# A change to a kernel

A Trainium2 kernel in raw Bass. Each change is traced through the code before it is run; then its result is given, and at the end why.

## The inputs

From the reference program:

~~~python
D_MODEL = 1024
BATCH = 1
SEQ = 1024
DEPTH = 1
N_MIXERS = 3
PLE_DIM = 256
EPS = 1e-6
ATTN_HEADS = 16
ATTN_KV_HEADS = 4
ATTN_HEAD_DIM = 64
WINDOW = 128
ATTN_BLOCK = 128
CONV_WIDTH = 31
SSM_EXPAND = 2
SSM_D_INNER = SSM_EXPAND * D_MODEL
SSM_HEAD_DIM = 64
SSM_HEADS = SSM_D_INNER // SSM_HEAD_DIM
SSM_GROUPS = 8
SSM_STATE = 128
SSM_CONV = 4
SSM_CHUNK = 128
MLP_HIDDEN = 4 * D_MODEL
kernel_name = "hybrid_swa_conformer_ssd_trunk"
~~~

The reference program's inputs, by name, type and shape:

~~~text
x: float32 [1, 1024, 1024]
p: float32 [1, 1, 1024, 256]
mix_norm_g: float32 [1, 1024]
mlp_norm_g: float32 [1, 1024]
ple_norm_g: float32 [1, 1024]
a_wqkv: float32 [1, 1024, 1536]
a_q_norm_g: float32 [1, 64]
a_k_norm_g: float32 [1, 64]
a_sinks: float32 [1, 16]
a_wo: float32 [1, 1024, 1024]
b_w_pw1: float32 [0, 1024, 2048]
b_b_pw1: float32 [0, 2048]
b_w_dw: float32 [0, 31, 1024]
b_b_dw: float32 [0, 1024]
b_ln_g: float32 [0, 1024]
b_ln_b: float32 [0, 1024]
b_w_pw2: float32 [0, 1024, 1024]
b_b_pw2: float32 [0, 1024]
c_w_in: float32 [0, 1024, 6176]
c_w_conv: float32 [0, 4, 4096]
c_b_conv: float32 [0, 4096]
c_dt_bias: float32 [0, 32]
c_A_log: float32 [0, 32]
c_D: float32 [0, 32]
c_norm_g: float32 [0, 2048]
c_w_out: float32 [0, 2048, 1024]
m_w1: float32 [1, 1024, 4096]
m_w2: float32 [1, 4096, 1024]
ple_w_proj: float32 [1, 256, 1024]
ple_w_gate: float32 [1, 1024, 1024]
~~~

## The kernel

This version passes the check below. Parts that the changes do not touch are left out, as marked.

~~~python
from contextlib import ExitStack
import concourse.bass as bass
from concourse import mybir
F32 = mybir.dt.float32
F32R = mybir.dt.float32r
U32 = mybir.dt.uint32
ALU = mybir.AluOpType
ACT = mybir.ActivationFunctionType
AX = mybir.AxisListType
P = 128
BANK = 512
EPS = 1e-6
# ... lines 13 to 29 left out
def trunk_layer(nc, x, x_first, x_turned, p_turned, mlp_g, ple_g, wqkv, sinks, wo, w1, w2, w_proj, w_gate, out):
    T, D = x.shape
    H = sinks.shape[0]
    HD = wo.shape[0] // H
    QKV = wqkv.shape[1]
    KV = (QKV // HD - H) // 2
    G = H // KV
# ... lines 37 to 43 left out
    assert (KT, NB, G, KV, HD, NG, PT, NC) == (8, 8, 4, 4, 64, 8, 2, 2)
# ... lines 45 to 52 left out
    with ExitStack() as ctx:
# ... lines 54 to 85 left out
        nmax = sb("nmax", [P, 2, G], F32)
        rmax = sb("rmax", [P, 2, G], F32)
        denom = sb("denom", [P, 2, G], F32)
        rden = sb("rden", [P, 2, G], F32)
# ... lines 90 to 102 left out
        probs = sb("probs", [P, 2, G, P + 2], F32, in_a)
# ... lines 104 to 319 left out
        rden_ready = sem("rden_ready")
        probs_ready = sem("probs_ready")
# ... lines 322 to 581 left out
            for s in range(NB * NC):
                c, b = piece_of(s)
                for i, (_, cols) in enumerate(last_pieces if s == NB * NC - 1 else ((0, slice(0, BANK)),)):
                    sp.wait_ge(out_ready, s + 1 + i)
                    there = slice(c * BANK + cols.start, c * BANK + cols.stop)
                    sp.dma_start(out[b * P:(b + 1) * P, there], RES[:, b, there]).then_inc(out_done, 16)
            sp.wait_ge(out_done, 16 * (NB * NC + 1))
        @block.gpsimd
        def _(pool):
            pool.memset(half[:], -0.5).then_inc(half_ready, 1)
            pool.memset(ident[:], 0.0).then_inc(ident_ready, 1)
            pool.wait_ge(ident_ready, 1)
            pool.affine_select(out=ident[:], in_=ident[:], compare_op=ALU.not_equal, fill=1.0,
                               base=0, pattern=[[-1, P]], channel_multiplier=1).then_inc(ident_ready, 1)
            pool.wait_ge(half_ready, 1)
            def row_norm(squares, var_sem, rstd_sem, b):
                stand(pool, squares, b + 1)
                pool.tensor_scalar(row_var[:], row_ssq[:], 1.0 / D, EPS, ALU.mult, ALU.add).then_inc(var_sem, 1)
                pool.wait_ge(var_sem, b + 1)
                pool.tensor_tensor(row_rstd[:], row_var[:], half[:, 0:1], ALU.pow).then_inc(rstd_sem, 1)
            def x_norm(b):
                stand(pool, x_squared, b + 1)
                pool.tensor_scalar(row_var[:], row_ssq[:], 1.0 / D, EPS, ALU.mult, ALU.add).then_inc(x_var, 1)
                pool.wait_ge(x_var, b + 1)
                pool.tensor_tensor(row_rstd[:], row_var[:], half[:, 0:1], ALU.pow).then_inc(x_rstd, 1)
                pool.tensor_scalar(row_eps[:], row_var[:], EPS, 1.0, ALU.mult, ALU.mult).then_inc(x_eps, 1)
                stand(pool, x_eps, b + 1)
            def scale_x(b):
                pool.wait_ge(xt_in, 16 * b + 16)
                pool.tensor_tensor(xt, xt, mix_col.unsqueeze(2).to_broadcast([P, KT, P]),
                                   ALU.mult).then_inc(x_scaled, 1)
            def head_norm(X, b):
                stand(pool, summed[X], b + 1)
                pool.tensor_scalar(var[X][:], ssq[X][:], 1.0 / HD, row_eps[:], ALU.mult, ALU.add).then_inc(var_ready[X], 1)
                pool.wait_ge(var_ready[X], b + 1)
                pool.tensor_tensor(rstd[X][:], var[X][:], half[:, 0:NH[X]], ALU.pow).then_inc(rstd_ready[X], 1)
            pool.memset(kT[:].bitcast(F32), 0.0).then_inc(zeros_ready, 1)
            pool.memset(vprev[:], 0.0).then_inc(zeros_ready, 1)
            pool.memset(current[:], 1.0).then_inc(current_ready, 1)
            pool.wait_ge(current_ready, 1)
            pool.affine_select(out=current[:], in_=current[:], compare_op=ALU.is_ge, fill=0.0,
                               base=0, pattern=[[-1, P]], channel_multiplier=1).then_inc(current_ready, 1)
            pool.iota(dist[:], pattern=[[-1, 2 * P]], base=P, channel_multiplier=1,
                      allow_small_or_imprecise_dtypes=True).then_inc(dist_step, 1)
            pool.wait_ge(dist_step, 1)
            pool.affine_select(out=dist[:], in_=dist[:], compare_op=ALU.is_ge, fill=0.0,
                               base=P, pattern=[[-1, 2 * P]], channel_multiplier=1).then_inc(dist_step, 1)
            pool.wait_ge(dist_step, 2)
            pool.affine_select(out=dist[:], in_=dist[:], compare_op=ALU.is_ge, fill=0.0,
                               base=-1, pattern=[[1, 2 * P]], channel_multiplier=-1).then_inc(dist_step, 1)
            pool.wait_ge(dist_step, 3)
            pool.tensor_tensor(dist[:, 0:P], dist[:, 0:P], dist[:, P:2 * P], ALU.add).then_inc(dist_step, 1)
            pool.wait_ge(dist_step, 4)
            pool.affine_select(out=dist[:, P:2 * P], in_=dist[:, P:2 * P], compare_op=ALU.is_ge, fill=-1e3 * MASKED,
                               base=0, pattern=[[-1, P]], channel_multiplier=1).then_inc(dist_step, 1)
            pool.wait_ge(dist_step, 5)
            def bias_of(h, cols, ready):
                slope = 2.0 ** (-8.0 * (h + 1) / H)
                pool.tensor_scalar(bias[:, h, :], dist[:, cols], -slope, 1.0, ALU.mult, ALU.mult).then_inc(ready, 1)
            for h in range(H):
                if h == 11:
                    x_norm(0)
                    head_norm("k", 0)
                if h == 14:
                    head_norm("q0", 0)
                bias_of(h, slice(P, 2 * P), bias_first)
            def copy(to, what):
                return pool.tensor_scalar(to, what.bitcast(F32), 1.0, 1.0, ALU.mult, ALU.mult)
            def dv_hi_part(b):
                stand(pool, v_diffed, b + 1)
                if not (isinstance(b, int) and b == 0):
                    stand(pool, pv_done, 4 * b)
                copy(vz[:, 0, :, HI, :], by_head(vprev)).then_inc(dv_moved, 1)
            def keep_v(b):
                stand(pool, v_ready, 2 * b + 2)
                copy(vprev[:], vnext[:]).then_inc(dv_moved, 1)
            def mask_probs(t):
                stand(pool, pT_hi, t + 1)
                pool.affine_select(out=pT[:, HI, 0, :], in_=pT[:, HI, 1, :].bitcast(F32), compare_op=ALU.is_gt, fill=0.0,
                                   base=0, pattern=[[0, G], [-1, P]], channel_multiplier=1).then_inc(pT_masked, 1)
# ... lines 662 to 667 stand in the diff
                    stand(pool, exps_done, t - 1)
# ... lines 669 to 675 stand in the diff
                    x_norm(n + 1)
                    if not (isinstance(n, int) and n == NB - 2):
# ... lines 678 to 683 stand in the diff
                    keep_v(n)
# ... lines 685 to 693 stand in the diff
            place_sinks(0, 0)
            place_sinks(0, 1)
            head_norm("q8", 0)
            for j in range(GROUPS):
                pool.wait_ge(biased, G * (j + 1))
                for r in range(G):
# ... lines 700 to 717 stand in the diff
                body(n)
            body(NB - 1, last=True)
            mask_probs(NB * GROUPS - 1)
            with pool.Fori(0, NB) as b:
                row_norm(h_squared, h_var, h_rstd, b)
            with pool.Fori(NB, 2 * NB) as b:
                row_norm(h_squared, h_var, h_rstd, b)
        @block.scalar
        def _(act):
            def hi_unit(u, kind, k, free=()):
                for s, v in free:
                    wait(act, s, v)
                if isinstance(u, int) and u < U_W1:
                    act.wait_ge(wqkv_in(u)[0], 16 * (u // 10 + 1))
                    raw = raw_wqkv(u)
                else:
                    act.wait_ge(ring_in[k % 2], (u - (U_W1 + k % 2)) * 8 + 32)
                    raw = ring[:, k % 2, :]
                dst = split_to(kind, k, HI)
                nc.scalar.activation(dst, shaped(raw, dst), ACT.Copy).then_inc(w_hi, 1)
            def wo_hi_unit(k):
                act.wait_ge(projected["q8"], NB)
                act.wait_ge(wb_in[k], 16)
                nc.scalar.activation(wo_s[:, HI, k, :], wo_raw[:, k, :], ACT.Copy).then_inc(wo_hi, 1)
            def x_squares(b):
                act.wait_ge(x_in, 16 * (b + 1))
                wait(act, x_rstd, b)
                nc.scalar.activation(xn[:], xb[:], ACT.Square, accum_out=row_ssq[:]).then_inc(x_squared, 1)
            def xT_hi_part(b, par):
                act.wait_ge(x_scaled, b + 2)
                if not (isinstance(b, int) and b == 1):
                    act.wait_ge(projected["q8"], b - 1)
                nc.scalar.activation(xT_of[par][HI], xt, ACT.Copy).then_inc(xT_hi, 1)
            def first_xT_hi(hf):
                act.wait_ge(x_scaled, hf + 1)
                nc.scalar.activation(xT[:, HI, 4 * hf:4 * hf + 4, :], xt[:, 4 * hf:4 * hf + 4, :],
                                     ACT.Copy).then_inc(xT_hi, 1)
            def part_squares(X, b, par):
                act.wait_ge(projected[X], b + 1)
                if isinstance(b, int) and b == 0:
                    if X == "q0":
                        act.wait_ge(turned["k"], 1)
                    if X == "q8":
                        act.wait_ge(summed["q0"], 1)
                elif X == "q0":
                    act.wait_ge(summed["q8"], b)
                elif X == "k":
                    act.wait_ge(summed["q0"], b + 1)
                else:
                    act.wait_ge(turned["k"], b + 1)
                cols = NH[X] * HD
                nc.scalar.activation(kn[:, 0:cols], proj_bank(X, b, par)[:, 0:cols], ACT.Square).then_inc(squared[X], 1)
            def stage_v(b, par):
                act.wait_ge(projected["k"], b + 1)
                wait(act, v_ready, 2 * b)
                wait(act, dv_moved, 2 * b)
                act.wait_ge(x_rstd, b + 1)
                nc.scalar.activation(vnext[:], proj_bank("k", b, par)[:, KV * HD:2 * KV * HD], ACT.Copy,
                                     scale=row_rstd[:]).then_inc(v_staged, 1)
            def v_hi_part(b):
                act.wait_ge(v_staged, b + 1)
                wait(act, pv_done, 4 * b)
                nc.scalar.activation(vz[:, 1, :, HI, :], by_head(vnext), ACT.Copy).then_inc(v_hi, 1)
            def k_hi_part(b, par):
                act.wait_ge(turned["k"], b + 1)
                if isinstance(b, int) and b == 0:
                    act.wait_ge(zeros_ready, 1)
                wait(act, scores_ready, 8 * (b - 1))
                nc.scalar.activation(kT[:, HI, :, b % 3, :], proj_bank("k", b, par)[:].rearrange("p (a n) -> p a n", a=KV),
                                     ACT.Copy, scale=gk_col).then_inc(T_hi["k"], 1)
            def q_hi_part(X, b, odd):
                act.wait_ge(turned[X], b + 1)
                wait(act, scores_ready, 8 * b + (-4 if X == "q0" else 0))
                rows = q_rows(odd, HI)
                nc.scalar.activation(qT[rows, q_heads(X, odd), :], turn_bank[rows, :].rearrange("p (a n) -> p a n", a=G),
                                     ACT.Copy, scale=gq_s[rows, :]).then_inc(T_hi[X], 1)
            def exps(n, j):
                t, i = 4 * n + j, j % 2
                act.wait_ge(nmax_ready, t + 1)
                act.wait_ge(sink_placed, t + 1)
                for r in range(G):
                    row = probs[:, i, r, 0:P + 1]
                    ex = nc.scalar.activation(row, row, ACT.Exp, bias=nmax[:, i, r:r + 1],
# ... lines 801 to 844 left out
            def body(n, par, first=False, last=False):
                for j in range(GROUPS):
                    t = 4 * n + j
                    if last:
# ... lines 849 to 924 left out
            body(NB - 1, 1, last=True)
# ... lines 926 to 944 left out
            def step(b, odd, last=False):
                if not last:
# ... lines 947 to 959 left out
            step(NB - 1, True, last=True)
# ... lines 961 to 1196 left out
        def _(dve):
# ... lines 1198 to 1208 left out
            def first_scale(hf):
                dve.wait_ge(xt_in, 16)
                nc.vector.tensor_tensor(xt[:, 4 * hf:4 * hf + 4, :], xt[:, 4 * hf:4 * hf + 4, :],
                                        mix_col[:, 4 * hf:4 * hf + 4].unsqueeze(2).to_broadcast([P, 4, P]),
                                        ALU.mult).then_inc(x_scaled, 1)
            def first_xT_lo(hf):
                dve.wait_ge(xT_hi, hf + 1)
                nc.vector.tensor_tensor(xT[:, LO, 4 * hf:4 * hf + 4, :], xt[:, 4 * hf:4 * hf + 4, :],
                                        xT[:, HI, 4 * hf:4 * hf + 4, :].bitcast(F32),
                                        ALU.subtract).then_inc(xT_ready, 1)
            def head_sums(X, b):
                dve.wait_ge(squared[X], b + 1)
                cols = NH[X] * HD
                nc.vector.tensor_reduce(ssq[X][:], kn[:, 0:cols].rearrange("p (h d) -> p h d", d=HD), AX.X,
                                        ALU.add).then_inc(summed[X], 1)
            def head_scale(X, b, par):
                dve.wait_ge(rstd_ready[X], b + 1)
                if X == "k":
                    dve.wait_ge(v_staged, b + 1)
                cols = NH[X] * HD
                if X != "k":
                    wait(dve, turned[X], b)
                    nc.vector.tensor_tensor(
                        heads[X].rearrange("p (h d) -> p h d", d=HD),
                        proj_bank(X, b, par)[:, 0:cols].rearrange("p (h d) -> p h d", d=HD),
                        rstd[X][:].unsqueeze(2).to_broadcast([P, NH[X], HD]), ALU.mult).then_inc(normed[X], 1)
                    return
                nc.vector.tensor_tensor(
                    heads[X].rearrange("p (h a d) -> p h a d", a=2, d=HD),
                    proj_bank(X, b, par)[:, 0:cols].rearrange("p (h d) -> p h d", d=HD).unsqueeze(2)
                    .to_broadcast([P, NH[X], 2, HD]),
                    rstd[X][:].unsqueeze(2).unsqueeze(3).to_broadcast([P, NH[X], 2, HD]), ALU.mult
                ).then_inc(normed[X], 1)
            def k_lo_part(b, par):
                dve.wait_ge(T_hi["k"], b + 1)
                nc.vector.scalar_tensor_tensor(
                    out=kT[:, LO, :, b % 3, :], in0=proj_bank("k", b, par)[:].rearrange("p (a n) -> p a n", a=KV),
                    scalar=gk_col, in1=kT[:, HI, :, b % 3, :].bitcast(F32), op0=ALU.mult,
                    op1=ALU.subtract).then_inc(T_ready["k"], 1)
            def q_lo_part(X, b, odd):
                high, low = q_rows(odd, HI), q_rows(odd, LO)
                dve.wait_ge(T_hi[X], 2 * b + (1 + odd))
                nc.vector.scalar_tensor_tensor(
                    out=qT[low, q_heads(X, odd), :], in0=turn_bank[high, :].rearrange("p (a n) -> p a n", a=G),
                    scalar=gq_s[high, :], in1=qT[high, q_heads(X, odd), :].bitcast(F32), op0=ALU.mult,
                    op1=ALU.subtract).then_inc(T_ready[X], 1)
            def v_diff(b):
                dve.wait_ge(v_staged, b + 1)
                if isinstance(b, int) and b == 0:
                    dve.wait_ge(zeros_ready, 2)
                wait(dve, dv_moved, 2 * b)
                nc.vector.tensor_tensor(vprev[:], vprev[:], vnext[:], ALU.subtract).then_inc(v_diffed, 1)
            def v_lo_part(b):
                dve.wait_ge(v_hi, b + 1)
                nc.vector.tensor_tensor(vz[:, 1, :, LO, :], by_head(vnext), vz[:, 1, :, HI, :].bitcast(F32),
                                        ALU.subtract).then_inc(v_ready, 1)
                dve.wait_ge(dv_moved, 2 * b + 1)
                nc.vector.tensor_tensor(vz[:, 0, :, LO, :], by_head(vprev), vz[:, 0, :, HI, :].bitcast(F32),
                                        ALU.subtract).then_inc(v_ready, 1)
            def add_bias(n, j, first):
                t, i = 4 * n + j, j % 2
                then, now = before_and_now(n)
                if first:
                    dve.wait_ge(current_ready, 2)
                for half_bank in range(2):
                    stand(dve, scores_ready, 2 * t + (1 + half_bank))
                    nc.vector.copy_predicated(score_keys[half_bank][:, :, then, :],
                                              current[:].bitcast(U32).unsqueeze(1).to_broadcast([P, 2, P]),
                                              score_keys[half_bank][:, :, now, :]).then_inc(wrapped, 1)
                for r in range(G):
                    if r == 0:
                        if first:
                            dve.wait_ge(bias_first, G * (j + 1))
                        else:
                            dve.wait_ge(bias_full, G * (j + 1))
                        wait(dve, probs_turned, t - 1)
                    if r % 2 == 0:
                        stand(dve, wrapped, 2 * t + (1 + r // 2))
                    nc.vector.tensor_tensor_reduce(
                        probs[:, i, r, 0:P], score_keys[r // 2][:, r % 2, then, :],
                        bias[:, G * j + r, :], 1.0, 0.0, ALU.add, ALU.max, rmax[:, i, r:r + 1]).then_inc(biased, 1)
                dve.wait_ge(biased, 4 * t + 4)
                nc.vector.scalar_tensor_tensor(out=nmax[:, i, :], in0=rmax[:, i, :], scalar=-1.0,
                                               in1=nsink[:, G * j:G * j + G], op0=ALU.mult,
                                               op1=ALU.min).then_inc(nmax_ready, 1)
            def invert(n, j):
# ... lines 1295 to 1306 stand in the diff
                                        ALU.subtract).then_inc(pT_ready, 1)
            def add_low(n, hf):
                dve.wait_ge(attended, 4 * n + 2 * hf + 2)
                o = RES[:, n, hf * BANK:(hf + 1) * BANK]
                nc.vector.tensor_tensor(o, o, low_out(n, hf * BANK, BANK), ALU.add).then_inc(lows_added, 1)
            def last_part(n, j):
                t = 4 * n + j
                if j == 0:
                    add_bias(n, j, False)
                    wo_lo_unit(1)
                    head_scale("q8", n, 1)
                    pT_lo_part(t - 1, (j - 1) % 2)
                    v_diff(n)
                if j == 1:
                    add_bias(n, j, False)
                    q_lo_part("q8", n, 0)
                    q_lo_part("q8", n, 1)
                    pT_lo_part(t - 1, (j - 1) % 2)
                    v_lo_part(n)
                    wo_lo_unit(2)
                    wo_lo_unit(3)
                if j == 2:
                    add_bias(n, j, False)
                    oT_lo_half(1, 0)
                    pT_lo_part(t - 1, (j - 1) % 2)
                    wo_lo_unit(4)
                if j == 3:
                    add_bias(n, j, False)
# ... lines 1335 to 1341 stand in the diff
            def body(n, par, first=False, last=False):
                for j in range(GROUPS):
                    t = 4 * n + j
                    if last:
                        last_part(n, j)
                        continue
                    before_last = isinstance(n, int) and n == NB - 2
                    if j == 3:
                        head_scale("k", n + 1, 1 - par)
                    add_bias(n, j, first)
                    if j == 0:
                        head_sums("q8", n)
                    if j == 1:
                        q_lo_part("q8", n, 0)
                        q_lo_part("q8", n, 1)
                    if j == 2:
                        head_scale("q0", n + 1, 1 - par)
                        if before_last:
                            oT_lo_half(0, 0)
                            oT_lo_half(0, 1)
                        else:
                            xT_lo_part(n + 2, par)
                    if j == 3:
                        q_lo_part("q0", n + 1, 0)
                        q_lo_part("q0", n + 1, 1)
                        k_lo_part(n + 1, 1 - par)
# ... lines 1368 to 1374 stand in the diff
                        head_sums("q0", n + 1)
                    if j == 3 and before_last:
                        wo_lo_unit(0)
                        head_sums("q8", NB - 1)
                    if not (first and j < 1):
                        pT_lo_part(t - 1, (j - 1) % 2)
                    if j == 0:
                        v_diff(n)
                    if j == 1:
                        v_lo_part(n)
                    if j in (0, 2) and not first:
                        add_low(n - 1, j // 2)
            flat = RES[:].rearrange("p b n -> p (b n)")
            def wo_lo_unit(k):
                dve.wait_ge(wo_hi, k + 1)
                nc.vector.tensor_tensor(wo_s[:, LO, k, :], wo_raw[:, k, :], wo_s[:, HI, k, :].bitcast(F32),
                                        ALU.subtract).then_inc(wo_lo, 1)
            def oT_lo_half(b, hf):
                dve.wait_ge(oT_hi, 2 * b + (hf + 1))
                nc.vector.tensor_tensor(oT[:, hf, LO, :], flat[:, bass.ds(b * D + hf * BANK, BANK)],
                                        oT[:, hf, HI, :].bitcast(F32), ALU.subtract).then_inc(oT_ready, 1)
            dve.wait_ge(xt_in, 16)
            nc.vector.tensor_scalar(gq_s[:], gq_col, HD ** -0.5, None, ALU.mult).then_inc(gq_ready, 1)
            first_scale(0)
            first_scale(1)
            first_xT_lo(0)
            first_xT_lo(1)
            lo_unit(0, "kv", 0)
            lo_unit(1, "kv", 1)
            lo_unit(2, "kv", 2)
            lo_unit(3, "kv", 3)
            lo_unit(4, "q0", 0)
            head_sums("k", 0)
            lo_unit(5, "q0", 1)
            lo_unit(6, "q0", 2)
            lo_unit(7, "q0", 3)
            head_scale("k", 0, 0)
            lo_unit(8, "q8", 0)
            head_sums("q0", 0)
            k_lo_part(0, 0)
            lo_unit(9, "q8", 1)
            head_scale("q0", 0, 0)
            lo_unit(10, "q8", 2)
            q_lo_part("q0", 0, 0)
            q_lo_part("q0", 0, 1)
            lo_unit(11, "q8", 3)
            dve.wait_ge(consts_in, 16)
            nc.vector.tensor_scalar(nsink[:], sink[:], -1.0, None, ALU.mult)
            xT_lo_part(1, 1)
            body(0, 0, first=True)
            body(1, 1)
            for n in range(2, NB - 1):
                body(n, n % 2)
            body(NB - 1, 1, last=True)
            add_low(NB - 2, 0)
            add_low(NB - 2, 1)
            pT_lo_part(NB * GROUPS - 1, 1)
            oT_lo_half(1, 1)
            def add_attention(b, odd):
                dve.wait_ge(wo_half, half_done(b, 1))
                dve.wait_ge(xr_in, 16 * b + 16)
                dve.wait_ge(oT_ready, 2 * b + 2)
                for c in range(NC):
                    nc.vector.tensor_tensor(flat[:, bass.ds(b * D + c * BANK, BANK)], out_bank(b, odd, c)[:],
                                            xr[:, c * BANK:(c + 1) * BANK], ALU.add).then_inc(h_added, 1)
            def h_norm(b, bb, gains):
                dve.wait_ge(gain_in, 16 * gains)
                dve.wait_ge(h_rstd, bb + 1)
                nc.vector.scalar_tensor_tensor(out=hn[:], in0=flat[:, bass.ds(b * D, D)], scalar=row_rstd[:],
                                               in1=gain[:], op0=ALU.mult, op1=ALU.mult).then_inc(hn_ready, 1)
            def uT_lo_part(b, bb, banks):
                for hf in range(2):
                    dve.wait_ge(uT_hi, 2 * bb + (hf + 1))
                    nc.vector.tensor_tensor(uT[:, LO, 4 * hf:4 * hf + 4, bass.ds(b * P, P)],
                                            banks[hf][:].rearrange("p (k n) -> p k n", k=4),
                                            uT[:, HI, 4 * hf:4 * hf + 4, bass.ds(b * P, P)].bitcast(F32),
                                            ALU.subtract).then_inc(uT_ready, 1)
            def step(b, odd, last=False):
                if not last:
                    oT_lo_half(b + 1, 0)
# ... lines 1455 to 1473 left out
            step(NB - 1, True, last=True)
            def square(i):
                dve.wait_ge(z_relu, i + 1)
                nc.vector.tensor_tensor(z_of(i), ps[i % 4][:], z_of(i), ALU.mult).then_inc(z_squared, 1)
# ... lines 1478 to 1542 left out
            def join_chains(q):
# ... lines 1544 to 1550 left out
                if name == "z21":
                    dve.wait_ge(z_clipped, g)
                    nc.vector.tensor_tensor(buf, y[:], buf, ALU.mult).then_inc(zq_ready, 1)
# ... lines 1554 to 1561 left out
            def square_joined(q):
# ... lines 1563 to 1568 left out
                nc.vector.scalar_tensor_tensor(out=buf, in0=buf, scalar=0.0, in1=buf, op0=ALU.max,
                                               op1=ALU.mult).then_inc(zq_ready, 1)
# ... lines 1571 to 1718 left out
            def add_gated(s):
# ... lines 1720 to 1722 left out
                if s == NB * NC - 1:
                    for i, (at, half_cols) in enumerate(last_pieces):
                        dve.wait_ge(proj_done, s + 1 + i)
                        nc.vector.tensor_tensor(sig[:, s % 2, half_cols], ps[at][:, half_cols], sig[:, s % 2, half_cols],
                                                ALU.mult).then_inc(gated, 1)
# ... lines 1728 to 1740 left out
                nc.vector.tensor_tensor(there, proj, there, ALU.mult).then_inc(gated, 1)
# ... lines 1742 to 1838 left out
        def _(pe):
# ... lines 1840 to 1886 left out
            def scores(n, j):
# ... lines 1888 to 1892 left out
                for r in range(G):
                    dst = score_keys[r // 2][:, r % 2, :, :]
                    for m in (HI, LO):
                        mm = nc.tensor.matmul(dst, qT[:, G * j + r, :], kT[:, m, j, a:b + 1:b - a, :],
# ... lines 1897 to 1899 left out
            def turn_probs(n, j):
                t = 4 * n + j
                pe.wait_ge(probs_ready, t + 1)
                wait(pe, pT_ready, t - 1)
                for r in range(G):
                    mm = nc.tensor.transpose(pT_bank[j % 2][:, pos(r) * P:(pos(r) + 1) * P],
                                             probs[:, j % 2, r, 0:P], ident[:])
# ... lines 1907 to 1924 left out
            def body(n, par, first=False, last=False):
                for j in range(GROUPS):
                    scores(n, j)
                    if j == 0 and last:
                        project_out(0, False, ks=range(0, 1), cs=range(0, 1))
                    early = 4 if first else 6
                    if j == 0 and not last:
# ... lines 1932 to 1934 left out
                    if j == 1:
                        if not last:
# ... lines 1937 to 1940 left out
                        if not last:
                            project("k", n + 1, 1 - par, kts=range(early - 4, early - 2))
                    if j == 2 and not last:
                        project("k", n + 1, 1 - par, kts=range(early - 2, KT))
                    if j == 3 and not last:
# ... lines 1946 to 1949 left out
                    if last and j == 1:
                        project_out(0, False, ks=range(0, 1), cs=range(1, NC))
                        project_out(0, False, ks=range(1, 2))
                    if last and j == 3:
# ... lines 1954 to 1956 left out
                    if last and j == 2:
# ... lines 1958 to 1998 left out
            body(NB - 1, 1, last=True)
# ... lines 2000 to 2217 left out
~~~

## The check

Each version is built for the chip and then run in the instruction-level simulator with its race detector on. The run must end, and the outputs must be finite and agree with the reference within bounds. A version can fail by a data race, a semaphore race, a deadlock, NaN or inf, wrong values, a read of memory that it has not written, or a refusal by the build. The simulator fills memory that was never written with NaN and refuses most reads of bytes that still belong to an earlier tile. The race detector takes semaphore waits and drains, with what follows from them, as order. Queue order serves between TensorE's matmuls and transposes, except in the row-tile case below; on another engine it does not order a compute instruction's write after an earlier compute instruction's read, whatever the distance. It also counts as data races, when nothing orders them, two engines on one PSUM bank and 32-partition quadrant, reads included; two matmuls from different row tiles of one tiling mode into one bank and quadrant; and two Pool instructions in which different Q7 cores both read or both write the same 16 partitions, the cores being counted from each operand's start partition. A wait on an engine's compute instruction covers its earlier compute instructions. Most reads of SBUF or PSUM bytes last written under another tensor's name are refused, padding included.

## Change 1, to the kernel above

~~~diff
--- before.py
+++ after.py
@@ -662,6 +662,12 @@
                 stand(pool, pT_ready, t + 1)
                 pool.affine_select(out=pT[:, LO, 0, :], in_=pT[:, LO, 1, :].bitcast(F32), compare_op=ALU.is_gt, fill=0.0,
                                    base=0, pattern=[[0, G], [-1, P]], channel_multiplier=1).then_inc(pT_masked, 1)
+            def scale_probs(n, j):
+                pool.wait_ge(rden_ready, 4 * n + j + 1)
+                for r in range(G):
+                    row = probs[:, j % 2, r, 0:P]
+                    scaled = pool.tensor_scalar(row, row, rden[:, j % 2, r:r + 1], 1.0, ALU.mult, ALU.mult)
+                scaled.then_inc(probs_ready, 1)
             def place_sinks(n, j):
                 t, i = 4 * n + j, j % 2
                 if not isinstance(t, int) or t >= 2:
@@ -669,7 +675,11 @@
                 pool.tensor_scalar(probs[:, i, :, P], sink[:, G * j:G * j + G], 1.0, 1.0, ALU.mult,
                                    ALU.mult).then_inc(sink_placed, 1)
             def body(n, last=False):
-                head_norm("q8", n)
+                if last:
+                    head_norm("q8", n)
+                scale_probs(n, 0)
+                if not last:
+                    head_norm("q8", n)
                 place_sinks(n, 1)
                 mask_probs(4 * n - 1)
                 if not last:
@@ -678,6 +688,7 @@
                         scale_x(n + 2)
                 place_sinks(n, 2)
                 dv_hi_part(n)
+                scale_probs(n, 1)
                 mask_probs(4 * n)
                 if not last:
                     head_norm("q0", n + 1)
@@ -685,9 +696,11 @@
                 place_sinks(n, 3)
                 if not last:
                     head_norm("k", n + 1)
+                scale_probs(n, 2)
                 mask_probs(4 * n + 1)
                 if not last:
                     place_sinks(n + 1, 0)
+                scale_probs(n, 3)
                 mask_probs(4 * n + 2)
             scale_x(1)
             pool.wait_ge(consts_in, 16)
@@ -700,18 +713,22 @@
                     bias_of(G * j + r, slice(0, P), bias_full)
                 if j == 0:
                     place_sinks(0, 2)
+                    scale_probs(0, 0)
                 if j == 1:
                     x_norm(1)
                     scale_x(2)
                     dv_hi_part(0)
                     place_sinks(0, 3)
+                    scale_probs(0, 1)
                     mask_probs(0)
                     head_norm("q0", 1)
                     keep_v(0)
                 if j == 2:
                     head_norm("k", 1)
+                    scale_probs(0, 2)
                     mask_probs(1)
                 if j == 3:
+                    scale_probs(0, 3)
                     mask_probs(2)
             place_sinks(1, 0)
             for n in range(1, NB - 1):
@@ -1295,12 +1312,6 @@
                 t, i = 4 * n + j, j % 2
                 dve.wait_ge(exps_done, t + 1)
                 nc.vector.reciprocal(rden[:, i, :], denom[:, i, :]).then_inc(rden_ready, 1)
-            def scale_probs(n, j):
-                t, i = 4 * n + j, j % 2
-                dve.wait_ge(rden_ready, t + 1)
-                nc.vector.tensor_tensor(probs[:, i, :, 0:P], probs[:, i, :, 0:P],
-                                        rden[:, i, :].unsqueeze(2).to_broadcast([P, G, P]),
-                                        ALU.mult).then_inc(probs_ready, 1)
             def pT_lo_part(t, odd):
                 dve.wait_ge(pT_hi, t + 1)
                 nc.vector.tensor_tensor(pT[:, LO, 1, :], pT_bank[odd][:], pT[:, HI, 1, :].bitcast(F32),
@@ -1335,7 +1346,6 @@
                     pT_lo_part(t - 1, (j - 1) % 2)
                     wo_lo_unit(5)
                 invert(n, j)
-                scale_probs(n, j)
                 if j == 3:
                     wo_lo_unit(6)
                     wo_lo_unit(7)
@@ -1368,7 +1378,6 @@
                     if j == 2:
                         head_sums("k", n + 1)
                     invert(n, j)
-                    scale_probs(n, j)
                     if j == 0:
                         head_scale("q8", n, par)
                     if j == 1:
~~~

### Trace

1. The hunks, in order.
 - Pool gains `scale_probs(n, j)`: a wait on `rden_ready`, four `tensor_scalar` instructions in place on `probs[:, j % 2, r, 0:P]` with scalar `rden[:, j % 2, r:r + 1]`, and one `probs_ready` increment on the fourth.
 - Pool `body`: `head_norm("q8", n)` comes first only when `last`; otherwise it follows `scale_probs(n, 0)`.
 - Pool `body`: `scale_probs(n, 1)`, `(n, 2)`, `(n, 3)` go before `mask_probs(4n)`, `(4n+1)`, `(4n+2)`.
 - Pool prologue, block 0: `scale_probs(0, 0..3)` in the `j` loop.
 - DVE: the definition of `scale_probs` and both calls go, with the wait `dve.wait_ge(rden_ready, t + 1)`.

2. Legality. `probs` and `rden` are F32 SBUF tensors, so Pool touches no PSUM. Is a `[P, 1]` pointer beside an immediate accepted there? `head_norm` on Pool already takes `1.0 / HD, row_eps[:]`, one immediate and one pointer. The order is swapped here, both ops are `mult`, and the result is probs × rden × 1.0, the former product. Every operand starts at partition 0, so each Q7 core handles its own 16 partitions and the cross-core clause does not apply.

3. Who writes the bytes before Pool reads them? ACT `exps` writes `probs` row 0:P+1. DVE `invert` does `dve.wait_ge(exps_done, t + 1)`, then `reciprocal ... .then_inc(rden_ready, 1)`. Pool waits `rden_ready` ≥ 4n+j+1 = t+1. For t = 0 this is 1, for t = 17 it is 18, for t = 31 it is 32. The chain ACT, DVE, Pool orders both `probs` and `rden`.

4. Is one increment on the fourth instruction enough for PE? `turn_probs` waits `probs_ready` ≥ t+1 and reads all four rows. A wait on an engine's compute instruction covers its earlier compute instructions by the check's rule, so the other three scalings are included. The total is 32, one per group, as before.

5. Slot reuse of `probs` and `rden`, two slots, t and t+2. DVE `add_bias` for t+2 does `wait(dve, probs_turned, t + 1)` before writing `probs`. PE's turn of group t follows `probs_ready` t+1, hence Pool's reads and writes. `invert` for t+2 comes after that `add_bias`, so it cannot overwrite `rden` under Pool's read. The line raising `probs_turned` is left out; its name and the existing wait place it on the turn.

6. Column P. `place_sinks` writes `probs[:, i, :, P]`, and scaling covers 0:P only, so the bytes are disjoint. Its own hazard against `exps` is covered by `stand(pool, exps_done, t - 1)`.

7. Which orders did the removed lines supply? PE waiting `probs_ready` used to cover every DVE instruction up to the scaling. It now reaches Pool, which waited on `invert`, the DVE instruction immediately before. The same DVE history is covered.

8. The removed DVE self-wait drained DVE at each group. Pairs across it: at j = 0, `head_sums("q8")` then `head_scale("q8")`; the latter waits `rstd_ready`, raised after Pool saw `summed`. At j = 1, `q_lo_part` then `head_sums("q0")`, `pT_lo_part`, `v_lo_part`: different buffers by name. At j = 2, `head_scale("q0")`, `xT_lo_part` and `head_sums("k")`, then `pT_lo_part` and `add_low` on `RES`. For n = 6 `oT_lo_half(0, ..)` reads block 0 while `add_low` writes block 5. At j = 3, `q_lo_part` and `k_lo_part`, then `pT_lo_part`, with `wo_lo_unit` and sums before it for n = 6. In the next group `stand(dve, wrapped, ...)` and `dve.wait_ge(biased, 4 * t + 4)` drain DVE again. ACT's later write of `denom` for t+2 waits `nmax_ready` t+3, which covers `reciprocal` t.

9. Deadlock in the prologue. Pool j = 0: `biased` ≥ 4, then `place_sinks(0, 2)` needs `exps_done` 1, then `rden_ready` 1. DVE meanwhile needs only `head_sums("q8", 0)` before `invert(0, 0)`. Its later `head_scale("q8", 0)` is served by the head norm issued before the loop. j = 1: `dv_hi_part(0)` needs `v_diffed` 1, at the end of DVE j = 0; then `rden_ready` 2. `head_norm("q0", 1)` comes after and is needed by DVE only at j = 2. j = 2: `head_norm("k", 1)` needs `head_sums("k", 1)`, which stands before `invert(0, 2)`. DVE's `head_scale("k", 1)` is at j = 3. j = 3: `rden_ready` 4, after which `place_sinks(1, 0)` needs `exps_done` 3. No cycle among these lines.

10. A middle body, n = 3 (t = 12..15). Pool waits `rden_ready` 13 while the sink for t = 12 was placed in body 2. DVE's prefix before `invert(3, 0)` is `add_bias` and `head_sums("q8", 3)`. The moved `head_norm("q8", 3)` feeds only `head_scale("q8", 3)`, which stands after `invert`. `mask_probs(11)` needs `pT_ready` 12, which DVE gives after `invert(3, 0)`, so scaling ahead of it delays nothing on DVE. `place_sinks(3, 1)` needs `exps_done` 12, already met.

11. Does any wait before `scale_probs(3, 1)` need the turn of group 13? `dv_hi_part(3)` waits `pv_done` 12, the attention of group 11. That needs `mask_probs(11)`, which is earlier on Pool. It also needs PE not to place that attention after `turn_probs` of group 13; that PE placement is left out. `x_norm(4)` waits on ACT `x_squares(4)`, whose placement is also left out. DVE's `v_lo_part(3)` in the same j = 1 already needs `dv_moved` 7, so both must finish by that point. A two-group lag of attention behind the turns would be needed for a cycle, and no printed line shows one.

12. Remaining groups of that body. `head_norm("k", 4)` needs `head_sums("k", 4)`, before `invert(3, 2)`. `place_sinks(4, 0)` needs `exps_done` 15, that of group 14, before `scale_probs(3, 3)`.

13. The last body, n = 7. `last_part` runs `head_scale("q8", 7)` before `invert(7, 0)`. Would Pool block on `rden_ready` 29 before the norm? The `if last:` branch issues `head_norm("q8", 7)` first, and its `summed` comes from body 6, j = 3. That cycle is avoided. `pT_lo_part(27)` before `invert(7, 0)` needs the scaling of group 27, done in body 6. At j = 1, `v_lo_part(7)` precedes `invert(7, 1)` and needs `dv_moved` 15; Pool issues `dv_hi_part(7)` before `scale_probs(7, 1)`, and `mask_probs(27)` before that. At j = 2 and j = 3 `pT_lo_part(29)` and `(30)` need scalings 29 and 30, each earlier on Pool. `place_sinks(7, 3)` precedes `scale_probs(7, 2)`.

14. Weighing. No race, illegal operand or changed value appears. The riskiest new access is Pool's read of `rden` and rewrite of `probs` beside DVE's reuse two groups later; `wait(dve, probs_turned, t - 1)` closes it. The riskiest new order, the last block's q8 norm, is closed by `if last: head_norm("q8", n)`. The residue is a deadlock through unseen PE or ACT order around `dv_hi_part`. The forecast is a pass.

Verdict before the run: it passes the check (chance of passing: 83 in 100).

### Result

The version passed the check. It also gave the right result on a Trainium2 chip.

## Why change 1 passed

A near version deadlocked:

~~~text
DeadlockException: Deadlock detected!
simulate(): machine quiescent with 15 timeline(s) still parked — deadlock:
  Core 0: DVE waits for PL, PL waits for DVE.
  The program has branches, so an instruction said to be still to come may never run.
  Core 0: DVE is stuck at I-4108 (EventSemaphore, just before kernel.py:1245): q8_rstd_ready (Sem157) is 7 and must be >= 8. PL I-1276 (TensorTensor, kernel.py:617
~~~

From that version to this one:

~~~diff
--- before.py
+++ after.py
@@ -676,6 +676,9 @@
                                    ALU.mult).then_inc(sink_placed, 1)
             def body(n, last=False):
+                if last:
+                    head_norm("q8", n)
                 scale_probs(n, 0)
-                head_norm("q8", n)
+                if not last:
+                    head_norm("q8", n)
                 place_sinks(n, 1)
                 mask_probs(4 * n - 1)
~~~

The place most easily broken is the last block's cycle between DVE and Pool. In `last_part` at j = 0, DVE runs `head_scale("q8", n, 1)`, which waits `rstd_ready["q8"]` ≥ 8, before `invert(n, j)`, the only source of `rden_ready` 29. Pool's `scale_probs(7, 0)` waits for that 29. The order on Pool must therefore be `head_norm("q8", 7)` first, and `if last: head_norm("q8", n)` gives it.

The near version called `scale_probs(n, 0)` first in every body. Its message says DVE is stuck with `q8_rstd_ready (Sem157) is 7 and must be >= 8`, and that DVE and PL wait for each other. Seven is the count after blocks 0 to 6; the eighth increment is the last block's norm, queued on Pool behind `scale_probs(7, 0)`. The Pool side of the message is cut off, so its wait on `rden_ready` is likely, read from the code.

In the other bodies DVE calls `invert(n, j)` before `head_scale("q8", n, par)`, so Pool may scale first. The deciding rule comes from the code: each engine issues its waits in program order, and the two orders must not leave each engine waiting for an increment that the other has queued behind its own wait. Data order holds through `exps_done`, `rden_ready`, `probs_ready` and `probs_turned`.

The trace in hindsight. The forecast was right. Step 13 decided it: it asked whether Pool would block on `rden_ready` 29 before the norm, and closed it with the `if last:` branch, the very lines the near version lacks.

Recounted: `q8` norms 7 before the last body and 8 after, `rden_ready` 29 for t = 28, 32 groups in all.

Step 11 rested on left-out PE and ACT order, step 5 on the unprinted increment of `probs_turned`, and step 8 on left-out lines and on names for several pairs. The pass settles the step 11 doubt about a cycle round `dv_hi_part` for the simulated program, and the chip run gave the right result too.

To carry over. When work with a wait moves from one engine's queue to another's, compare both queues' orders in each variant of the loop body: here, for `q8` at j = 0, the last block calls `head_scale` before `invert`, while the other blocks do the reverse.
